# A change to a kernel

A Trainium2 kernel in Tile for eight cores. Each change is traced through the code before it is run; then its result is given, and at the end why.

## The inputs

From the reference program:

~~~python
D_MODEL = 1024
BATCH = 1
SEQ = 1024
DEPTH = 1
SB_HEAD_DIM = 64
SB_WIDTH = D_MODEL // 4
SB_HEADS = SB_WIDTH // SB_HEAD_DIM
SB_BLOCK = 128
DN_HEAD_DIM = 128
DN_WIDTH = D_MODEL // 2
DN_HEADS = DN_WIDTH // DN_HEAD_DIM
DN_CONV = 4
DN_CHUNK = 64
HG_VAL_DIM = 64
HG_KEY_DIM = 64
HG_WIDTH = D_MODEL // 4
HG_HEADS = HG_WIDTH // HG_VAL_DIM
HG_KEY_WIDTH = HG_HEADS * HG_KEY_DIM
HG_CHUNK = 16
D_MIX = SB_WIDTH + DN_WIDTH + HG_WIDTH
SPLIT_SIZES = (SB_WIDTH, SB_WIDTH, SB_WIDTH,
               3 * DN_WIDTH, DN_WIDTH, DN_HEADS, DN_HEADS,
               HG_KEY_WIDTH, HG_KEY_WIDTH, HG_WIDTH, HG_WIDTH)
D_IN_PROJ = sum(SPLIT_SIZES)
D_FF = -(-8 * D_MODEL // (3 * 256)) * 256
EPS = 1e-6
kernel_name = "hybrid_sb_gdn_hgrn2_trunk"
_drawn_inputs = setup_float32
def setup_float32(seed: int = 0) -> dict:
    key = jax.random.key(0)
    ks = jax.random.split(key, 20)
    f32 = jnp.float32
    def gain(k, shape):
        return 1.0 + 0.02 * jax.random.normal(k, shape, f32)
    dt = jnp.exp(jax.random.uniform(ks[6], (DEPTH, DN_HEADS), f32, math.log(1e-3), math.log(1e-1)))
    return {
        "x": jax.random.normal(ks[0], (BATCH, SEQ, D_MODEL), f32),
        "norm1": gain(ks[1], (DEPTH, D_MODEL)),
        "w_in": jax.random.normal(ks[2], (DEPTH, D_MODEL, D_IN_PROJ), f32) * D_MODEL ** -0.5,
        "sb_gain": gain(ks[3], (DEPTH, SB_HEAD_DIM)),
        "dn_conv": jax.random.normal(ks[4], (DEPTH, DN_CONV, 3 * DN_WIDTH), f32) * DN_CONV ** -0.5,
        "dn_a_log": jnp.log(jax.random.uniform(ks[5], (DEPTH, DN_HEADS), f32, 1.0, 16.0)),
        "dn_dt_bias": dt + jnp.log(-jnp.expm1(-dt)),
        "dn_gain": gain(ks[7], (DEPTH, DN_HEAD_DIM)),
        "hg_lb_logits": 0.1 * jax.random.normal(ks[8], (DEPTH, HG_KEY_WIDTH), f32),
        "hg_gain": gain(ks[9], (DEPTH, HG_VAL_DIM)),
        "w_out": jax.random.normal(ks[10], (DEPTH, D_MIX, D_MODEL), f32) * D_MIX ** -0.5,
        "norm2": gain(ks[11], (DEPTH, D_MODEL)),
        "w_gate": jax.random.normal(ks[12], (DEPTH, D_MODEL, D_FF), f32) * D_MODEL ** -0.5,
        "w_up": jax.random.normal(ks[13], (DEPTH, D_MODEL, D_FF), f32) * D_MODEL ** -0.5,
        "w_down": jax.random.normal(ks[14], (DEPTH, D_FF, D_MODEL), f32) * D_FF ** -0.5,
        "final_norm": gain(ks[15], (D_MODEL,)),
    }
def setup_float32(seed=0):
    import zlib
    import numpy as np
    out = dict(_drawn_inputs(seed))
    spreads = {}
    factors = {'norm1': 3.024,
     'sb_gain': 5.097,
     'dn_gain': 7.365,
     'hg_gain': 8.0,
     'norm2': 4.456,
     'final_norm': 2.861}
    for name, (base, spread) in spreads.items():
        noise = np.random.default_rng([zlib.crc32(name.encode()), seed]).standard_normal(out[name].shape)
        drawn = base * np.exp(spread * noise) if base else spread * noise
        out[name] = __import__('jax').numpy.asarray(drawn.astype(out[name].dtype))
    for name, factor in factors.items():
        out[name] = (out[name] * factor).astype(out[name].dtype)
    return out
def setup_inputs():
    return {k: jnp.asarray(v).astype(jnp.bfloat16) for k, v in setup_float32(0).items()}
~~~

## The kernel

This version passes the check below. Parts that the changes do not touch are left out, as marked.

~~~python
import numpy as np
import ml_dtypes
import concourse.bass as bass
from concourse import mybir
from concourse.kernels.custom_comms.mesh import (
    tile_mesh_allgather_device,
    tile_mesh_alltoall_device,
)
F32 = mybir.dt.float32
BF = mybir.dt.bfloat16
AF = mybir.ActivationFunctionType
OP = mybir.AluOpType
AX = mybir.AxisListType
EPS = 1e-6
LE = "natural_log_exp_and_others"
# ... lines 16 to 22 left out
def _tables():
    i = np.arange(128)
    t = {}
    t["ident"] = np.eye(128)
    t["tri"] = (i[:, None] <= i[None, :]).astype(np.float64)
    t["negm"] = np.where(i[None, :] >= i[:, None], 0.0, -1e30)
    lm = []
    for s in LEVELS:
        m = np.zeros((128, 128))
        blk = i // (2 * s)
        sec = (i // s) % 2
# ... lines 34 to 40 stand in the diff
    for s in LOW:
        if s == 0:
            hm.append((ps[:, None] == a[None, :]).astype(np.float64))
        else:
            hm.append(((ps[:, None] // (2 * s) == a[None, :] // (2 * s)) & ((ps[:, None] // s) % 2 == 0)
                       & ((a[None, :] // s) % 2 == 1)).astype(np.float64))
    t["hmask"] = np.concatenate(hm, 1)
    t["bmask"] = (i[:, None] // 32 == i[None, :] // 32).astype(np.float64)
    return t
def kernel(tc, ins, outs):
    nc = tc.nc
    V, S, G, T, SP = nc.vector, nc.scalar, nc.gpsimd, nc.tensor, nc.sync
    act = S.activation
# ... lines 54 to 58 left out
    st = ExitStack()
    with st:
        pers = st.enter_context(tc.sbuf_pool(name="pers", bufs=1))
        psum = st.enter_context(tc.psum_pool(name="psum", bufs=1))
        def P(shape, dt, name, pool=pers):
            return pool.tile(shape, dt, name=name)
        def pp(dt=F32):
            return psum.tile([128, 512 if dt == F32 else 1024], dt, name="pp", tag="pp", bufs=4)
        def pq(dt=F32):
            return psum.tile([128, 1024 if dt == F32 else 2048], dt, name="pq", tag="pq", bufs=2)
        ident = P([128, 128], BF, "ident")
# ... lines 70 to 73 left out
        d_id = nc.inline_tensor(tabs["ident"].astype(ml_dtypes.bfloat16), name="c_id")
# ... lines 75 to 78 left out
        sbm = cst_b[:, 448:576]
        hmask = cst_b[:, 576:768]
        bmask = cst_b[:, 768:896]
        eps = P([128, 1], F32, "eps")
        V.memset(eps[:], EPS)
        one1 = P([128, 1], BF, "one1")
        V.memset(one1[:], 1.0)
        S.preload_act_table_set(LE)
# ... lines 87 to 91 left out
        send = P([128, 8, 128], BF, "send")
        recv = P([128, 8, 128], BF, "recv")
        gmul = P([128, 8, 128], BF, "gmul")
        n12c = P([128, 16], F32, "n12c")
        n1c, n2c = n12c[:, 0:8], n12c[:, 8:16]
        gains = P([128, 256], BF, "gains")
        ab = ExitStack()
        phAB = ab.enter_context(tc.sbuf_pool(name="phAB", bufs=1))
        hT = P([128, 8, 1024], BF, "hT", phAB)
        w6 = P([128, 8, 448], BF, "w6", phAB)
        wab = P([128, 8, 2], BF, "wab", phAB)
        cvr = P([12, 128], BF, "cvr", phAB)
        scal = P([128, 2], BF, "scal", phAB)
        wz = P([128, 8, 768], BF, "wz", phAB)
        hTo = P([128, 8, 128], BF, "hTo", phAB)
        x_all = P([128, 8, 1024], BF, "x_all", phAB)
        r4 = spid % 4
        sel = spid // 4
        selr = sel * r4
        A = [2824, 3080, 0, 512, 3336, 256]
        B = [1280, 1344, 768, 832, 1792, 1856]
        win_v = w_in[0].rearrange("(k p) c -> p k c", p=128)
        def ldx(n):
            SP.dma_start(out=x_all[:, n, :], in_=x[0, 128 * n:128 * (n + 1), :])
        def ldw(j):
            off = SP.snap(A[j] + 64 * r4 + sel * (B[j] - A[j]) + 64 * selr)
            SP.dma_start(out=w6[:, :, 64 * j:64 * (j + 1)], in_=win_v[:, :, bass.ds(off, 64)])
        S.dma_start(out=ident[:], in_=d_id[:, :])
        S.dma_start(out=n12[0:8, :], in_=ins["norm1"][0, :].rearrange("(k p) -> k p", p=128))
        S.dma_start(out=n12[8:16, :], in_=ins["norm2"][0, :].rearrange("(k p) -> k p", p=128))
# ... lines 122 to 137 left out
        SP.dma_start(out=scal[:, 0:1], in_=ins["dn_a_log"][0:1, bass.ds(r4, 1)].broadcast_to([128, 1]))
        SP.dma_start(out=scal[:, 1:2], in_=ins["dn_dt_bias"][0:1, bass.ds(r4, 1)].broadcast_to([128, 1]))
# ... lines 140 to 151 left out
        for c in range(3):
            cs = slice(512 * c, 512 * c + 512)
# ... lines 154 to 160 left out
        tile_mesh_alltoall_device(tc, recv[:], send[:], replica_groups=GROUP)
        with tc.manual_schedule(engines=ENG):
            _post(nc, tc, dict(locals()))
def norm_scale(E, ss, rstd, n_el):
    act = E["act"]
    act(rstd, ss, AF.Ln, bias=E["eps"][:], scale=1.0 / n_el)
    act(rstd, rstd, AF.Exp, scale=-0.5)
def _phase_a(nc, tc, E, dn, hook):
    V, S, G, T = nc.vector, nc.scalar, nc.gpsimd, nc.tensor
    act, pp, ident = E["act"], E["pp"], E["ident"]
    x_all, hT, w6, wab, n12c, n1c = E["x_all"], E["hT"], E["w6"], E["wab"], E["n12c"], E["n1c"]
    pool = E["apool"]
    pt = pp(BF)
    T.transpose(pt[:, 0:16], E["n12"][:, :], ident[0:16, 0:16])
    V.tensor_copy(n12c[:], pt[:, 0:16])
    bc = lambda n: n1c.unsqueeze(2).broadcast_to([128, 8, n])
    def fold(j):
        sl = w6[:, :, 64 * j:64 * j + 64]
        G.tensor_tensor(sl, sl, bc(64), OP.mult)
    ss = [pool.tile([128, 1], F32, name="ss", tag="ss", bufs=8) for _ in range(8)]
    ptts = {}
# ... lines 182 to 200 stand in the diff
        if 1 <= n < 9:
            norm_scale(E, ss[n - 1][:], ss[n - 1][:], 1024)
            trans(n - 1)
        if n >= 2:
            evac(n - 2)
        if n == 1:
            for j in range(6):
                fold(j)
                if dn and j == 1:
                    G.tensor_tensor(wab[:], wab[:], bc(2), OP.mult)
        if n >= 6:
            hook(n)
    if not dn:
        G.tensor_copy(w6[:, :, 384:448], w6[:, :, 320:384])
def _hto(nc, E):
    G = nc.gpsimd
    gpid = G.partition_id()
    G.tensor_tensor(E["hTo"][:], E["hT"][:, :, bass.ds(gpid * 128, 128)],
# ... lines 219 to 234 stand in the diff
    def fin():
# ... lines 236 to 251 stand in the diff
    recv, gmul, w_out_t, x_own, n2c = E["recv"], E["gmul"], E["w_out_t"], E["x_own"], E["n2c"]
    wg_t, wu_t, P = E["wg_t"], E["wu_t"], E["P"]
    phC = E["st"].enter_context(tc.sbuf_pool(name="phC", bufs=1))
    wg2 = P([128, 8, 1280], BF, "wg2", phC)
# ... lines 256 to 259 left out
    for c in range(0, 1280, 512):
        cs, gs = slice(c, min(1280, c + 512)), slice(1536 + c, min(2816, 2048 + c))
# ... lines 262 to 267 left out
    SP.dma_start(out=fin_g[:], in_=ins["final_norm"].rearrange("(a c) -> a c", a=1).broadcast_to([128, 1024]))
    mix = P([128, 8, 128], BF, "mix", phC)
    mixT = P([128, 8, 128], BF, "mixT", phC)
    ptt = pp(BF)
    for h in range(2):
        ks = slice(4 * h, 4 * h + 4)
        V.tensor_tensor(mix[:, ks, :], recv[:, ks, :], gmul[:, ks, :], OP.mult)
# ... lines 275 to 283 left out
        ps = pp()
# ... lines 285 to 311 left out
    for c in range(6):
# ... lines 313 to 322 left out
        sg = phC.tile([128, 512], F32, name="sg", tag="sg", bufs=2)
# ... lines 324 to 334 left out
    for hf in range(2):
        cs = slice(512 * hf, 512 * hf + 512)
        for j in range(22):
            T.matmul(dps[:, cs], ffT[:, j, :], wd_t[:, j, cs], start=j == 0, stop=j == 21)
        V.tensor_tensor(x2[:, cs], dps[:, cs], x1[:, cs], OP.add)
        act(junk2[:, cs], x2[:, cs], AF.Square, accum_out=ss3[:, hf:hf + 1])
    V.tensor_tensor(ss3[:, 2:3], ss3[:, 0:1], ss3[:, 1:2], OP.add)
    norm_scale(E, ss3[:, 2:3], ss3[:, 3:4], 1024)
    fin = P([128, 1024], BF, "fin", phC)
    V.scalar_tensor_tensor(fin[:], x2[:], ss3[:, 3:4], fin_g[:], OP.mult, OP.mult)
    every = w_out_t
    tile_mesh_allgather_device(tc, every[:], fin[:], "R p c -> S p R c", replica_groups=GROUP)
    ov = E["out"][0].rearrange("(r p) c -> p r c", p=128)
    for r in range(8):
        (SP if r % 2 == 0 else S).dma_start(out=ov[:, r, :], in_=every[:, r, :])
def _sb_hg(nc, tc, E):
    V, S, G, T = nc.vector, nc.scalar, nc.gpsimd, nc.tensor
    act = S.activation
    pp, pq = E["pp"], E["pq"]
    hT, w6, ident, identf = E["hT"], E["w6"], E["ident"], E["identf"]
    sbm, hmask, bmask, eps = E["sbm"], E["hmask"], E["bmask"], E["eps"]
    send = E["send"]
    with tc.sbuf_pool(name="shp", bufs=1) as pool, tc.manual_schedule(engines=ENG):
        def P(shape, dt, name):
# ... lines 359 to 402 stand in the diff
            for n in range(4):
                for k in range(8):
# ... lines 405 to 410 stand in the diff
        V.tensor_tensor(d[:].rearrange("p (c t) -> p c t", t=128), last.broadcast_to([128, 4, 128]), bc, OP.subtract)
# ... lines 412 to 426 stand in the diff
            e = pool.tile([128, 512], BF, name="e", tag="e", bufs=3)
            ev = e[:].rearrange("p (b h s) -> p b h s", h=2, s=s)
            t = P([128, 512], BF, "lv%d" % s)
            tv = t[:].rearrange("p (b h s) -> p b h s", h=2, s=s)
            qv = qq[:].rearrange("p (b h s) -> p b h s", h=2, s=s)
            kv = kk_[:].rearrange("p (b h s) -> p b h s", h=2, s=s)
# ... lines 433 to 438 stand in the diff
                V.tensor_tensor(dv[:, :, 1, :], bv[:, :, 1, :], mid, OP.subtract)
# ... lines 440 to 460 stand in the diff
        V.tensor_copy(St[0][:], kvp[0:64, 0:64])
        G.tensor_copy(Sbf[0:64, 1, :], St[0][:])
        for c in range(1, 4):
# ... lines 464 to 471 stand in the diff
        for c in range(3):
# ... lines 473 to 489 stand in the diff
                for j in range(3):
                    s = LOW[3 * g3 + j]
                    for c in range(4):
                        for a in range(4):
                            ts = slice(128 * c + 32 * a, 128 * c + 32 * a + 32)
                            if s == 0:
                                l_, r_ = kk_[r, ts], qq[r, ts]
                            else:
                                l_ = r_ = lv[s, "flat"][r, ts]
                            T.matmul(lo[32 * a:32 * a + 32, 128 * j + 32 * c:128 * j + 32 * c + 32], l_, r_,
                                     start=True, stop=True)
                V.tensor_tensor(prod[:, 3 * g3:3 * g3 + 3, :].rearrange("p l (c t) -> p l c t", c=4),
# ... lines 502 to 507 stand in the diff
            V.tensor_tensor(ST[:, 4 * hh:4 * hh + 4, :].rearrange("p c (a t) -> p c a t", a=4),
                            red[:, 0:128].rearrange("p (c t) -> p c t", c=4).unsqueeze(2).broadcast_to([128, 4, 4, 32]),
                            bmask.rearrange("p (a t) -> p a t", a=4).unsqueeze(1).broadcast_to([128, 4, 4, 32]), OP.mult)
            act(ST[0:64, 4 * hh:4 * hh + 4, 64:128], hi[0:64, 0:256].rearrange("p (c t) -> p c t", c=4), AF.Copy)
# ... lines 512 to 586 stand in the diff
    pp, pq = E["pp"], E["pq"]
    hT, w6, wab, cvr, scal = E["hT"], E["w6"], E["wab"], E["cvr"], E["scal"]
    ident, tri, negm, lmask, eps, one1 = (E[k] for k in ("ident", "tri", "negm", "lmask", "eps", "one1"))
    send = E["send"]
    with tc.sbuf_pool(name="dnp", bufs=1) as pool, tc.manual_schedule(engines=ENG):
        def P(shape, dt, name, tag=None):
            return pool.tile(shape, dt, name=name, tag=tag or name)
        E["apool"] = pool
        pre = [P([128, 1032], BF, "pre%d" % j) for j in range(3)]
        for j in range(3):
            G.memset(pre[j][:, 0:3], 0.0)
        slot = {1: 0, 0: 1, 2: 2}
        def proj(j, half, eng, step):
            ps = pp()
            for k in range(8):
                T.matmul(ps[:], w6[:, k, 128 * slot[j]:128 * slot[j] + 128], hT[:, k, 512 * half:512 * half + 512],
                         start=k == 0, stop=k == 7)
                if k % step == step - 1 and k < 7:
                    yield
            dst = pre[j][:, 3 + 512 * half:3 + 512 * half + 512]
            if eng is V:
                V.tensor_copy(dst, ps[:])
            else:
                act(dst, ps[:], AF.Copy)
        pk0 = proj(1, 0, S, 2)
        _phase_a(nc, tc, E, True, lambda n: next(pk0, None))
        run = lambda gen: [None for _ in gen]
        pt = pp(BF)
        T.transpose(pt[:, 0:12], cvr[:, :], ident[0:12, 0:12])
        cw = P([128, 12], F32, "cw")
        V.tensor_copy(cw[:], pt[:, 0:12])
        dg = P([128, 12, 128], BF, "dg")
        abp = pp()
# ... lines 620 to 626 stand in the diff
        sc32 = P([128, 2], F32, "sc32")
        V.tensor_copy(sc32[:], scal[:])
        xa = P([128, 8], F32, "xa")
        V.tensor_scalar(xa[:], abv[:, 0, :], sc32[:, 1:2], None, OP.add)
        ea = P([128, 8], F32, "ea")
        V.scalar_tensor_tensor(ea[:], xa[:], -1.0, xa[:], OP.mult, OP.min)
        act(ea[:], ea[:], AF.Exp)
        act(ea[:], ea[:], AF.Ln, bias=1.0)
        act(sc32[:, 0:1], sc32[:, 0:1], AF.Exp)
        beta = P([128, 8], F32, "beta")
        act(beta[:], abv[:, 1, :], AF.Exp, scale=-1.0)
        V.tensor_scalar(sc32[:, 0:1], sc32[:, 0:1], -1.0, None, OP.mult)
        V.scalar_tensor_tensor(ea[:], xa[:], 0.0, ea[:], OP.max, OP.add)
# ... lines 640 to 642 left out
        G.tensor_copy(grow[:], gg[:].unsqueeze(2).broadcast_to([128, 8, 128]))
        for j in (2, 0):
            for t in range(4):
                c = 4 * j + t
                G.tensor_tensor(dg[:, c, :], ident[:], cw[:, c:c + 1].broadcast_to([128, 128]), OP.mult)
        V.tensor_scalar(beta[:], beta[:], 1.0, None, OP.add)
# ... lines 649 to 651 left out
        idb = ident[:].unsqueeze(1).broadcast_to([128, 8, 128])
# ... lines 653 to 655 left out
        G.memset(mh[:], -0.5)
        Qz = [P([128, 8, 128], BF, "Qz%d" % i) for i in range(4)]
        for i in range(4):
            G.memset(Qz[i][:], 0.0)
        sil = P([128, 2, 1024], BF, "sil")
        sst = P([128, 16], F32, "sst")
        def conv(j, half, step=4):
            ps = pp()
            for t in range(4):
                T.matmul(ps[:], dg[:, 4 * j + t, :], pre[j][:, 512 * half + t:512 * half + t + 512], start=t == 0, stop=t == 3)
                if t % step == step - 1 and t < 3:
                    yield
            cs = slice(512 * half, 512 * half + 512)
            if j == 0:
                act(sil[:, j, cs], ps[:], AF.Silu)
            else:
                sgk = pool.tile([128, 512], F32, name="sgk", tag="sgk", bufs=2)
                act(sgk[:], ps[:], AF.Exp, scale=-1.0)
                act(sgk[:], sgk[:], AF.Ln, bias=1.0)
# ... lines 675 to 681 stand in the diff
                V.tensor_tensor(sq[:, cs], sil[:, j, cs], sil[:, j, cs], OP.mult)
                for c in range(4):
                    n = 4 * half + c
# ... lines 685 to 698 stand in the diff
                V.scalar_tensor_tensor(Em[:, n, :], rowb[:, 128 * n:128 * n + 128], gc[:, n:n + 1], negm,
                                       OP.subtract, OP.min)
            act(Em[:, 4 * h:4 * h + 4, :], Em[:, 4 * h:4 * h + 4, :], AF.Exp)
        erow = P([128, 1024], BF, "erow")
        act(erow[:], rowb[:], AF.Exp)
        sumsq(1)
# ... lines 705 to 710 left out
        G.tensor_tensor(rk[:], ssk, mh[:], OP.pow)
# ... lines 712 to 714 left out
        V.tensor_tensor(kds[:], glast[:], gc[:], OP.subtract)
        cd = P([128, 8], F32, "cd")
        act(cd[:], glast[:], AF.Exp)
        egc = P([128, 8], F32, "egc")
        act(egc[:], gc[:], AF.Exp)
        act(kds[:], kds[:], AF.Exp)
        S.preload_act_table_set("silu_and_others")
        XP, YP = pq(), pq()
        for g in range(2):
            T.matmul(XP[:, 512 * g:512 * g + 512], ident[:], X[:, 4 * g:4 * g + 4, :], start=True, stop=False,
                     skip_group_check=True)
        N = P([128, 8, 128], BF, "N")
        for g in range(2):
            ps = pp()
            for c in range(4):
                n = 4 * g + c
                kc = sil[:, 1, 128 * n:128 * n + 128]
                T.matmul(ps[:, 128 * c:128 * c + 128], kc, kc, start=True, stop=True)
            for c in range(4):
# ... lines 734 to 741 stand in the diff
        V.tensor_scalar(egc[:], egc[:], -1.0, None, OP.mult)
        irk = P([128, 8], F32, "irk")
        V.tensor_tensor(irk[:], ssk, rk[:], OP.mult)
# ... lines 745 to 747 left out
        def level(li, g):
            s = LEVELS[li]
            Q = Qz[li % 4]
            v1 = lambda t, n, h: t[:, n, :].rearrange("p (b h s) -> p b h s", h=2, s=s)[:, :, h, :]
            v4 = lambda t, h: t[:, 4 * g:4 * g + 4, :].rearrange("p n (b h s) -> p (n b) h s", h=2, s=s)[:, :, h, :]
            pv = lambda t, n, h: t[:, 128 * n:128 * n + 128].rearrange("p (b h s) -> p b h s", h=2, s=s)[:, :, h, :]
            pv4 = lambda t, h: t[:, 512 * g:512 * g + 512].rearrange("p (b h s) -> p b h s", h=2, s=s)[:, :, h, :]
            q1 = pp()
            for c in range(4):
                n = 4 * g + c
                T.matmul(q1[:, 64 * c:64 * c + 64].rearrange("p (b s) -> p b s", s=s), N[:, n, :], v1(X, n, 0),
                         start=True, stop=True)
            msk = lmask[:, 64 * li:64 * li + 64]
            if s == 64:
                V.tensor_tensor(v4(Q, 0), q1[:, 0:256].rearrange("p (n s) -> p n s", n=4),
                                msk.unsqueeze(1).broadcast_to([128, 4, 64]), OP.mult)
            else:
                V.tensor_tensor(Q[:, 4 * g:4 * g + 4, :].rearrange("p n (b h s) -> p n b h s", h=2, s=s)[:, :, :, 0, :],
                                q1[:, 0:256].rearrange("p (n b s) -> p n b s", n=4, s=s),
                                msk.rearrange("p (b s) -> p b s", s=s).unsqueeze(1).broadcast_to([128, 4, 64 // s, s]),
                                OP.mult)
            yield
            if li < 6:
                for n in range(4 * g, 4 * g + 4):
                    T.matmul(pv(XP, n, 0), Y[:, n, :], v1(Q, n, 0), start=False, stop=False, skip_group_check=True)
                act(v4(X, 0), pv4(XP, 0), AF.Copy)
            for n in range(4 * g, 4 * g + 4):
                T.matmul(pv(YP, n, 1), Q[:, n, :], v1(Y, n, 1), start=False, stop=False, skip_group_check=True)
            if g == 1:
                act(v4(Y, 1), pv4(YP, 1), AF.Copy)
            else:
                V.tensor_copy(v4(Y, 1), pv4(YP, 1))
# ... lines 780 to 812 left out
        qdec = P([128, 8, 128], BF, "qdec", "dg")
        def fills():
# ... lines 815 to 818 left out
            G.tensor_tensor(VK[:, :, 0:128], Vt[:], b8(irk[:]), OP.mult)
            for half in range(2):
                yield from proj(0, half, S, 4)
                yield
            for half in range(2):
                yield from conv(0, half, 2)
                yield
            sumsq(0)
            yield
            G.tensor_tensor(qdec[:], sil[:, 0, :].rearrange("p (n c) -> p n c", n=8),
# ... lines 829 to 833 left out
        fl = fills()
        for li in range(7):
            lg = [level(li, g) for g in range(2)]
            next(lg[0])
# ... lines 838 to 849 stand in the diff
        UW = P([128, 8, 256], BF, "UW", "g4")
        PT = P([128, 8, 128], BF, "PT", "pre0")
        RT = P([128, 8, 128], BF, "RT", "pre1")
        def uw(n):
            ps = pp()
            T.matmul(ps[:, 0:256], Y[:, n, :], VK[:, n, :], start=True, stop=True)
            act(UW[:, n, :], ps[:, 0:256], AF.Copy, scale=brk[:, n:n + 1])
        def prt(n):
            ps = pp()
            T.matmul(ps[:, 0:256], UW[:, n, 128:256], KA[:, n, :], start=True, stop=True)
            V.tensor_copy(PT[:, n, :], ps[:, 0:128])
            V.tensor_tensor(RT[:, n, :], ps[:, 128:256], qdec[:, n, :], OP.add)
# ... lines 862 to 866 left out
        S.preload_act_table_set(LE)
        Sf = [P([128, 128], F32, "Sf%d" % i) for i in range(2)]
        Sb = P([128, 8, 128], BF, "Sb", "pre2")
        OPS = pq()
        sso = P([128, 8], F32, "sso")
# ... lines 872 to 874 left out
        for n in range(8):
            oc = slice(128 * n, 128 * n + 128)
            if n < 7:
                ps = pp()
                T.matmul(ps[:, 0:128], KA[:, n, 0:128], UW[:, n, 0:128], start=True, stop=n == 0)
                if n > 0:
                    T.matmul(ps[:, 0:128], PT[:, n, :], Sb[:, n, :], start=False, stop=True)
                    V.scalar_tensor_tensor(Sb[:, n + 1, :], Sf[(n + 1) % 2][:], cd[:, n:n + 1], ps[:, 0:128], OP.mult, OP.add)
                    V.scalar_tensor_tensor(Sf[n % 2][:], Sf[(n + 1) % 2][:], cd[:, n:n + 1], ps[:, 0:128], OP.mult, OP.add)
                else:
                    V.tensor_copy(Sb[:, 1, :], ps[:, 0:128])
                    V.tensor_copy(Sf[0][:], ps[:, 0:128])
            T.matmul(OPS[:, oc], KA[:, n, 128:256], UW[:, n, 0:128], start=True, stop=n == 0)
            if n > 0:
# ... lines 889 to 901 stand in the diff
~~~

## The check

Each version is built for the chip and then run in the instruction-level simulator with its race detector on. The run must end, and the outputs must be finite and agree with the reference within bounds. A version can fail by a data race, a semaphore race, a deadlock, NaN or inf, wrong values, a read of memory that it has not written, or a refusal by the build. The simulator fills memory that was never written with NaN and refuses most reads of bytes that still belong to an earlier tile. Tile gives a tile its slot at its first write; tiles of one tag take their slots in the order in which the code first writes them, while other ready work may be reordered; a deadlock over slots is found when the kernel is built.

## Change 1, to the kernel above

~~~diff
--- before.py
+++ after.py
@@ -34,7 +34,7 @@
         m[(blk[:, None] == blk[None, :]) & (sec[:, None] == 1) & (sec[None, :] == 0)] = -1.0
         lm.append(m[:, sec == 0])
     t["lmask"] = np.concatenate(lm, 1)
-    t["sbm"] = (i[None, :] < i[:, None]).astype(np.float64)
+    t["sbm"] = np.where(i[None, :] < i[:, None], 0.0, -1e30)
     a = np.arange(32)
     ps = i % 32
     hm = []
@@ -182,19 +182,26 @@
     def square(n):
         src = x_all[:, n, :]
         if n in (3, 6):
-            jv = pool.tile([128, 1024], BF, name="jv", tag="jv", bufs=1)
+            jv = pool.tile([128, 1024], BF, name="jv", tag="wT", bufs=2)
             V.scalar_tensor_tensor(jv[:], src, 1.0, src, OP.mult, OP.mult, accum_out=ss[n][:])
         else:
-            junk = pool.tile([128, 1024], BF, name="junk", tag="junk", bufs=1)
+            junk = pool.tile([128, 1024], BF, name="junk", tag="wT", bufs=2)
             act(junk[:], src, AF.Square, accum_out=ss[n][:])
     def trans(n):
         hh = pool.tile([128, 1024], BF, name="hh", tag="hh", bufs=2)
-        V.tensor_scalar(hh[:], x_all[:, n, :], ss[n][:], None, OP.mult)
+        if n in (2, 5):
+            G.tensor_scalar(hh[:], x_all[:, n, :], ss[n][:], None, OP.mult)
+        else:
+            V.tensor_scalar(hh[:], x_all[:, n, :], ss[n][:], None, OP.mult)
         ptts[n] = pp(BF)
         for k in range(8):
             T.transpose(ptts[n][:, 128 * k:128 * k + 128], hh[:, 128 * k:128 * k + 128], ident[:])
     def evac(n):
-        V.tensor_copy(hT[:, :, 128 * n:128 * n + 128], ptts[n][:].rearrange("p (k t) -> p k t", k=8))
+        src = ptts[n][:].rearrange("p (k t) -> p k t", k=8)
+        if n in (4, 7):
+            act(hT[:, :, 128 * n:128 * n + 128], src, AF.Copy)
+        else:
+            V.tensor_copy(hT[:, :, 128 * n:128 * n + 128], src)
     for n in range(10):
         if n < 8:
             square(n)
@@ -219,16 +226,17 @@
                     E["n1c"].unsqueeze(2).broadcast_to([128, 8, 128]), OP.mult)
 def _gate_parts(nc, E):
     V, T = nc.vector, nc.tensor
-    act, pp, hTo, wz, gmul, gains = E["act"], E["pp"], E["hTo"], E["wz"], E["gmul"], E["gains"]
+    act, pq, hTo, wz, gmul, gains = E["act"], E["pq"], E["hTo"], E["wz"], E["gmul"], E["gains"]
     ez = E["apool"].tile([128, 768], F32, name="ez", tag="ez")
     st = {}
     def mm(k):
         if k == 0:
-            st["z"], st["g"] = pp(), pp()
-        T.matmul(st["z"][:, :], hTo[:, k, :], wz[:, k, 0:512], start=k == 0, stop=k == 7)
+            t = pq()
+            st["z"], st["g"] = t[:, 0:512], t[:, 512:1024]
+        T.matmul(st["z"], hTo[:, k, :], wz[:, k, 0:512], start=k == 0, stop=k == 7)
         T.matmul(st["g"][:, 0:256], hTo[:, k, :], wz[:, k, 512:768], start=k == 0, stop=k == 7)
     def acts():
-        act(ez[:, 0:512], st["z"][:], AF.Exp, scale=-1.0)
+        act(ez[:, 0:512], st["z"], AF.Exp, scale=-1.0)
         act(ez[:, 512:768], st["g"][:, 0:256], AF.Exp, scale=-1.0)
         act(ez[:], ez[:], AF.Ln, bias=1.0)
         act(ez[:], ez[:], AF.Exp, scale=-1.0)
@@ -236,16 +244,10 @@
         V.tensor_copy(gmul[:, 0:4, 0:64], gains[:, 0:64].unsqueeze(1).broadcast_to([128, 4, 64]))
         V.tensor_tensor(gmul[:, 0:4, 64:128], ez[:, 512:768].rearrange("p (h c) -> p h c", h=4),
                         gains[:, 64:128].unsqueeze(1).broadcast_to([128, 4, 64]), OP.mult)
-        V.tensor_tensor(ez[:, 0:512], st["z"][:], ez[:, 0:512], OP.mult)
+        V.tensor_tensor(ez[:, 0:512], st["z"], ez[:, 0:512], OP.mult)
         V.tensor_tensor(gmul[:, 4:8, :], ez[:, 0:512].rearrange("p (h c) -> p h c", h=4),
                         gains[:, 128:256].unsqueeze(1).broadcast_to([128, 4, 128]), OP.mult)
     return mm, acts, fin
-def _gates(nc, E):
-    mm, acts, fin = _gate_parts(nc, E)
-    for k in range(8):
-        mm(k)
-    acts()
-    fin()
 def _post(nc, tc, E):
     V, S, G, T, SP = nc.vector, nc.scalar, nc.gpsimd, nc.tensor, nc.sync
     act, pp, pq, ident, ins = E["act"], E["pp"], E["pq"], E["ident"], E["ins"]
@@ -359,44 +361,107 @@
             return pool.tile(shape, dt, name=name)
         f512 = lambda nm: pool.tile([128, 512], F32, name=nm, tag="f512", bufs=4)
         E["apool"] = pool
-        _phase_a(nc, tc, E, False, lambda n: None)
+        zer = P([128, 1], F32, "zer")
+        V.memset(zer[:], 0.0)
+        sbq = P([128, 512], BF, "sbq")
+        kk = P([128, 1024], BF, "kk")
+        early = {}
+        def sq_mm(hh, k):
+            if k == 0 and hh == 0:
+                early["sq"] = pp()
+            T.matmul(early["sq"][64 * hh:64 * hh + 64, :], w6[:, k, 128:192], hT[:, k, 512 * hh:512 * hh + 512],
+                     start=k == 0, stop=k == 7)
+            if k == 7:
+                act(sbq[64 * hh:64 * hh + 64, :], early["sq"][64 * hh:64 * hh + 64, :], AF.Copy)
+        def kk_mm(half, k):
+            if k == 0:
+                early["kk"] = pp()
+            T.matmul(early["kk"][:], w6[:, k, 320:448], hT[:, k, 512 * half:512 * half + 512], start=k == 0, stop=k == 7)
+            if k == 7:
+                act(kk[:, 512 * half:512 * half + 512], early["kk"][:], AF.Copy)
+        def hook(n):
+            if n < 8:
+                for k in range(4 * (n - 6), 4 * (n - 5)):
+                    sq_mm(0, k)
+            else:
+                for k in range(4 * (n - 8), 4 * (n - 7)):
+                    kk_mm(0, k)
+        _phase_a(nc, tc, E, False, hook)
         _hto(nc, E)
-        hq_ps, hf_ps, sq_ps = pp(), pp(), pp()
-        for ps, slot in ((hf_ps, 1), (hq_ps, 0), (sq_ps, 2)):
+        S.preload_act_table_set("sigmoid_and_others")
+        kps = {}
+        def zsig(i):
+            hh = i // 4
+            L = 128 * (i + 1)
+            r = slice(64 * hh, 64 * hh + 64)
+            z = pq()
+            qs = sbq[r, 128 * (i % 4):128 * (i % 4) + 128]
+            for c0 in range(0, L, 512):
+                c1 = min(L, c0 + 512)
+                T.matmul(z[:, c0:c1], qs, kk[r, c0:c1], start=True, stop=False, skip_group_check=True)
+            T.matmul(z[:, L - 128:L], ident[:], sbm, start=False, stop=True, skip_group_check=True)
+            kps[i] = P([128, L], F32, "kp%d" % i)
+            act(kps[i][:], z[:, 0:L], AF.Sigmoid, scale=-0.125)
+        wts = {}
+        def scan(i):
+            L = 128 * (i + 1)
+            Pt = pool.tile([128, 1026], F32, name="Pt", tag="Pt", bufs=2)
+            G.memset(Pt[:, L:L + 1], 1.0)
+            V.tensor_tensor_scan(Pt[:, 0:L][:, ::-1], kps[i][:][:, ::-1], zer[:].broadcast_to([128, L]), 1.0,
+                                 OP.mult, OP.add)
+            wts[i] = pool.tile([128, 1024], BF, name="wt", tag="hh", bufs=2)
+            G.tensor_tensor(wts[i][:, 0:L], Pt[:, 1:L + 1], Pt[:, 0:L], OP.subtract)
+        def tr(i):
+            L = 128 * (i + 1)
+            pw = pp(BF)
+            for j in range(i + 1):
+                T.transpose(pw[:, 128 * j:128 * j + 128], wts[i][:, 128 * j:128 * j + 128], ident[:])
+            wT = pool.tile([128, 1024], BF, name="wT", tag="wT", bufs=2)
+            act(wT[:, 0:L], pw[:, 0:L], AF.Copy)
+            wts[i] = wT
+        def pv(i):
+            for j in range(i + 1):
+                T.matmul(obank[:, 64 * i:64 * i + 64], wts[i][:, 128 * j:128 * j + 128], VI[:, j, 0:64],
+                         start=j == 0, stop=j == i)
+        def proj(slot):
+            ps = pp()
             for k in range(8):
                 for hh in range(2):
                     T.matmul(ps[64 * hh:64 * hh + 64, :], w6[:, k, 64 * slot:64 * slot + 64],
                              hT[:, k, 512 * hh:512 * hh + 512], start=k == 0, stop=k == 7)
+            return ps
+        for k in range(8):
+            sq_mm(1, k)
+        zsig(3)
+        for k in range(8):
+            kk_mm(1, k)
+        scan(3)
+        zsig(7)
+        scan(7)
+        hf_ps = proj(1)
+        kk_ = P([128, 512], BF, "kk_")
+        act(kk_[:], hf_ps[:], AF.Sigmoid, scale=-1.0)
+        zsig(6)
+        hq_ps = proj(0)
+        eq = f512("eq")
+        act(eq[:], hq_ps[:], AF.Sigmoid)
+        scan(6)
+        for i in (5, 4, 2, 1, 0):
+            zsig(i)
+        S.preload_act_table_set(LE)
+        qq = P([128, 512], BF, "qq")
+        V.tensor_tensor(qq[:], hq_ps[:], eq[:], OP.mult)
         t1 = f512("t1")
         act(t1[:], hf_ps[:], AF.Abs)
         act(t1[:], t1[:], AF.Exp, scale=-1.0)
         act(t1[:], t1[:], AF.Ln, bias=1.0)
+        scan(5)
         logf = P([128, 512], F32, "logf")
         V.scalar_tensor_tensor(logf[:], hf_ps[:], 0.0, t1[:], OP.min, OP.subtract)
-        eq = f512("eq")
-        act(eq[:], hq_ps[:], AF.Exp, scale=-1.0)
-        act(eq[:], eq[:], AF.Ln, bias=1.0)
-        act(eq[:], eq[:], AF.Exp, scale=-1.0)
-        kd = f512("kd")
-        V.tensor_tensor(kd[:], logf[:], hf_ps[:], OP.subtract)
-        kk_ = P([128, 512], BF, "kk_")
-        act(kk_[:], kd[:], AF.Exp)
-        zer = P([128, 1], F32, "zer")
-        V.memset(zer[:], 0.0)
         b = P([128, 512], F32, "b")
         for c in range(4):
             cs = slice(128 * c, 128 * c + 128)
             V.tensor_tensor_scan(b[:, cs], logf[:, cs], zer[:].broadcast_to([128, 128]), 0.0, OP.add, OP.add)
-        qq = P([128, 512], BF, "qq")
-        V.tensor_tensor(qq[:], hq_ps[:], eq[:], OP.mult)
-        sbq = P([128, 512], BF, "sbq")
-        act(sbq[:], sq_ps[:], AF.Copy)
-        kk = P([128, 1024], BF, "kk")
-        for half in range(2):
-            ps = pp()
-            for k in range(8):
-                T.matmul(ps[:], w6[:, k, 320:448], hT[:, k, 512 * half:512 * half + 512], start=k == 0, stop=k == 7)
-            act(kk[:, 512 * half:512 * half + 512], ps[:], AF.Copy)
         VI = P([128, 8, 128], BF, "VI")
         for g in range(2):
             ps = pp()
@@ -405,6 +470,8 @@
                     T.matmul(ps[:, 128 * n:128 * n + 128], hT[:, k, 128 * (4 * g + n):128 * (4 * g + n) + 128],
                              w6[:, k, 192:320], start=k == 0, stop=k == 7)
             act(VI[:, 4 * g:4 * g + 4, :], ps[:].rearrange("p (n c) -> p n c", n=4), AF.Copy)
+        obank = pq()
+        tr(3)
         bc = b[:].rearrange("p (c t) -> p c t", t=128)
         last = bc[:, :, 127:128]
         d = f512("d")
@@ -412,15 +479,9 @@
         e = pool.tile([128, 512], BF, name="e", tag="e", bufs=3)
         act(e[:], d[:], AF.Exp)
         kend = P([128, 512], BF, "kend")
-        G.tensor_tensor(kend[:], kk_[:], e[:], OP.mult)
-        e = pool.tile([128, 512], BF, name="e", tag="e", bufs=3)
-        act(e[:], b[:], AF.Exp)
-        qdec = P([128, 512], BF, "qdec")
-        G.tensor_tensor(qdec[:], qq[:], e[:], OP.mult)
-        dec = P([128, 4], F32, "dec")
-        act(dec[:].unsqueeze(2), last, AF.Exp)
+        V.tensor_tensor(kend[:], kk_[:], e[:], OP.mult)
         lv = {}
-        for s in (64, 32, 16, 8, 4, 2, 1):
+        def level(s):
             bv = b[:].rearrange("p (b h s) -> p b h s", h=2, s=s)
             nb = 256 // s
             mid = bv[:, :, 0, s - 1:s].broadcast_to([128, nb, s])
@@ -433,6 +494,7 @@
             if s == 1:
                 act(ev[:, :, 1, :], logf[:].rearrange("p (b h s) -> p b h s", h=2, s=1)[:, :, 1, :], AF.Exp)
                 G.tensor_copy(tv[:, :, 0, :], kv[:, :, 0, :])
+                G.tensor_tensor(tv[:, :, 1, :], qv[:, :, 1, :], ev[:, :, 1, :], OP.mult)
             else:
                 d = f512("d")
                 dv = d[:].rearrange("p (b h s) -> p b h s", h=2, s=s)
@@ -440,21 +502,41 @@
                 V.tensor_tensor(dv[:, :, 0, :], mid, bv[:, :, 0, :], OP.subtract)
                 act(e[:], d[:], AF.Exp)
                 G.tensor_tensor(tv[:, :, 0, :], kv[:, :, 0, :], ev[:, :, 0, :], OP.mult)
-            G.tensor_tensor(tv[:, :, 1, :], qv[:, :, 1, :], ev[:, :, 1, :], OP.mult)
+                G.tensor_tensor(tv[:, :, 1, :], qv[:, :, 1, :], ev[:, :, 1, :], OP.mult)
             lv[s] = tv
             lv[s, "flat"] = t
-        _gates(nc, E)
+        level(16)
+        level(8)
+        pv(3)
+        tr(7)
+        level(4)
+        level(2)
+        level(1)
+        e = pool.tile([128, 512], BF, name="e", tag="e", bufs=3)
+        act(e[:], b[:], AF.Exp)
+        qdec = P([128, 512], BF, "qdec")
+        V.tensor_tensor(qdec[:], qq[:], e[:], OP.mult)
+        dec = P([128, 4], F32, "dec")
+        act(dec[:].unsqueeze(2), last, AF.Exp)
+        scan(4)
+        pv(7)
+        tr(6)
+        level(64)
+        level(32)
         ptk = pp(BF)
         for c in range(4):
             T.transpose(ptk[:, 128 * c:128 * c + 128], kend[:, 128 * c:128 * c + 128], ident[:])
         kendT = P([128, 512], BF, "kendT")
         act(kendT[:], ptk[:, 0:512], AF.Copy)
+        pv(6)
         kvp = pp()
         for hh in range(2):
             for c in range(4):
                 T.matmul(kvp[64 * hh:64 * hh + 64, 64 * c:64 * c + 64],
                          kendT[:, 128 * c + 64 * hh:128 * c + 64 * hh + 64], VI[:, 4 * hh + c, 64:128],
                          start=True, stop=True)
+        scan(2)
+        tr(5)
         Sbf = P([128, 8, 64], BF, "Sbf")
         G.memset(Sbf[:], 0.0)
         St = [P([64, 64], F32, "St%d" % i) for i in range(4)]
@@ -464,8 +546,10 @@
             V.scalar_tensor_tensor(St[c][:], St[c - 1][:], dec[0:64, c:c + 1], kvp[0:64, 64 * c:64 * c + 64], OP.mult, OP.add)
             if c < 3:
                 G.tensor_copy(Sbf[0:64, c + 1, :], St[c][:])
+        pv(5)
         shp = pp()
         T.matmul(shp[64:128, 0:64], identf, St[3][:], start=True, stop=True)
+        scan(1)
         Sh = [P([128, 64], F32, "Sh%d" % i) for i in range(4)]
         V.tensor_copy(Sh[0][64:128, :], shp[64:128, 0:64])
         G.tensor_copy(Sbf[64:128, 4, :], Sh[0][64:128, :])
@@ -473,17 +557,11 @@
             V.scalar_tensor_tensor(Sh[c + 1][64:128, :], Sh[c][64:128, :], dec[64:128, c:c + 1],
                                    kvp[64:128, 64 * c:64 * c + 64], OP.mult, OP.add)
             G.tensor_copy(Sbf[64:128, 5 + c, :], Sh[c + 1][64:128, :])
+        scan(0)
+        gmm, gacts, gfin = _gate_parts(nc, E)
         ST = P([128, 8, 128], BF, "ST")
-        sig_pre = []
         for hh in range(2):
             r = slice(64 * hh, 64 * hh + 64)
-            hi = pp()
-            for c in range(4):
-                T.matmul(hi[0:64, 64 * c:64 * c + 64], lv[64][r, c, 0, :], lv[64][r, c, 1, :], start=True, stop=True)
-            for c in range(4):
-                for u in range(2):
-                    T.matmul(hi[64 * u:64 * u + 32, 256 + 32 * c:288 + 32 * c], lv[32][r, 2 * c + u, 0, :],
-                             lv[32][r, 2 * c + u, 1, :], start=True, stop=True)
             prod = pool.tile([128, 6, 128], BF, name="prod", tag="prod", bufs=2)
             for g3 in range(2):
                 lo = pp()
@@ -502,6 +580,19 @@
                                 lo[:, 0:384].rearrange("p (l c t) -> p l c t", l=3, c=4),
                                 hmask[:, 96 * g3:96 * g3 + 96].rearrange("p (l t) -> p l t", l=3).unsqueeze(2)
                                 .broadcast_to([128, 3, 4, 32]), OP.mult)
+            hi = pp()
+            for c in range(4):
+                T.matmul(hi[0:64, 64 * c:64 * c + 64], lv[64][r, c, 0, :], lv[64][r, c, 1, :], start=True, stop=True)
+            for c in range(4):
+                for u in range(2):
+                    T.matmul(hi[64 * u:64 * u + 32, 256 + 32 * c:288 + 32 * c], lv[32][r, 2 * c + u, 0, :],
+                             lv[32][r, 2 * c + u, 1, :], start=True, stop=True)
+            if hh == 0:
+                tr(4)
+                pv(4)
+            else:
+                tr(2)
+                pv(2)
             red = pp()
             for l in range(6):
                 T.matmul(red[:, 0:128], ident[:], prod[:, l, :], start=l == 0, stop=l == 5)
@@ -512,75 +603,28 @@
             for u in range(2):
                 act(ST[64 * u:64 * u + 32, 4 * hh:4 * hh + 4, 64 * u + 32:64 * u + 64],
                     hi[64 * u:64 * u + 32, 256:384].rearrange("p (c t) -> p c t", c=4), AF.Copy)
+        tr(1)
+        pv(1)
+        tr(0)
+        pv(0)
+        for k in range(8):
+            gmm(k)
         ops_ = pp()
         for n in range(8):
             c, hh = n % 4, n // 4
             T.matmul(ops_[:, 64 * n:64 * n + 64], ST[:, n, :], VI[:, n, 64:128], start=True, stop=False)
             T.matmul(ops_[:, 64 * n:64 * n + 64], qdec[:, 128 * c:128 * c + 128], Sbf[:, n, :], start=False, stop=True)
-        hgo = P([128, 512], F32, "hgo")
-        act(hgo[:], ops_[:], AF.Copy)
         ssx = P([128, 16], F32, "ssx")
-        def sumsq(src, lo):
+        for src, lo in ((obank[:, 0:512], 0), (ops_[:], 8)):
             sq = f512("sq")
             act(sq[:], src, AF.Square)
             V.tensor_reduce(ssx[:, lo:lo + 8], sq[:].rearrange("p (n c) -> p n c", n=8), axis=AX.X, op=OP.add)
-        sumsq(hgo[:], 0)
-        obank = pp()
-        tiles = {}
-        sbt = {}
-        def stage_a(i):
-            hh = i // 4
-            L = 128 * (i + 1)
-            r = slice(64 * hh, 64 * hh + 64)
-            z = pq()
-            qs = sbq[r, 128 * (i % 4):128 * (i % 4) + 128]
-            for c0 in range(0, L, 512):
-                c1 = min(L, c0 + 512)
-                T.matmul(z[:, c0:c1], qs, kk[r, c0:c1], start=True, stop=True)
-            kp = pool.tile([128, 1024], F32, name="kp", tag="kp", bufs=2)
-            sg = pool.tile([128, 1024], BF, name="sgm", tag="sgm", bufs=2)
-            act(kp[:, 0:L], z[:, 0:L], AF.Sigmoid, scale=-0.125)
-            act(sg[:, 0:L], z[:, 0:L], AF.Sigmoid, scale=0.125)
-            sbt[i] = (kp, sg)
-        def stage_b(i):
-            L = 128 * (i + 1)
-            kp, sg = sbt[i]
-            dg = slice(L - 128, L)
-            V.scalar_tensor_tensor(kp[:, dg], sbm, 1.0, kp[:, dg], OP.is_lt, OP.max)
-            G.tensor_tensor(sg[:, dg], sg[:, dg], sbm, OP.mult)
-            Pt = pool.tile([128, 1026], BF, name="Pt", tag="Pt", bufs=2)
-            G.memset(Pt[:, L + 1:L + 2], 1.0)
-            V.tensor_tensor_scan(Pt[:, 1:L + 1][:, ::-1], kp[:, 0:L][:, ::-1], zer[:].broadcast_to([128, L]), 1.0,
-                                 OP.mult, OP.add)
-            wt = pool.tile([128, 1024], BF, name="wt", tag="hh", bufs=2)
-            V.tensor_tensor(wt[:, 0:L], sg[:, 0:L], Pt[:, 2:L + 2], OP.mult)
-            pw = pp(BF)
-            for j in range(i + 1):
-                T.transpose(pw[:, 128 * j:128 * j + 128], wt[:, 128 * j:128 * j + 128], ident[:])
-            sbt[i] = pw
-        def stage_c(i):
-            L = 128 * (i + 1)
-            wT = pool.tile([128, 1024], BF, name="wT", tag="wT", bufs=2)
-            act(wT[:, 0:L], sbt[i][:, 0:L], AF.Copy)
-            for j in range(i + 1):
-                T.matmul(obank[:, 64 * i:64 * i + 64], wT[:, 128 * j:128 * j + 128], VI[:, j, 0:64],
-                         start=j == 0, stop=j == i)
-        order = [7, 6, 5, 4, 3, 2, 1, 0]
-        for u in range(10):
-            if u < 8:
-                stage_a(order[u])
-            if u == 7:
-                S.preload_act_table_set(LE)
-            if 1 <= u < 9:
-                stage_b(order[u - 1])
-            if u >= 2:
-                stage_c(order[u - 2])
-        sumsq(obank[:], 8)
-        act(ssx[:], ssx[:], AF.Ln, bias=eps[:], scale=1.0 / 64)
-        act(ssx[:], ssx[:], AF.Exp, scale=-0.5)
-        for src, lo in ((hgo, 0), (obank, 8)):
-            V.tensor_tensor(send[:, :, 64 - 8 * lo:128 - 8 * lo], src[:].rearrange("p (n c) -> p n c", n=8),
+            act(ssx[:, lo:lo + 8], ssx[:, lo:lo + 8], AF.Ln, bias=eps[:], scale=1.0 / 64)
+            act(ssx[:, lo:lo + 8], ssx[:, lo:lo + 8], AF.Exp, scale=-0.5)
+            V.tensor_tensor(send[:, :, 8 * lo:8 * lo + 64], src.rearrange("p (n c) -> p n c", n=8),
                             ssx[:, lo:lo + 8].unsqueeze(2).broadcast_to([128, 8, 64]), OP.mult)
+        gacts()
+        gfin()
 def _dn(nc, tc, E):
     V, S, G, T = nc.vector, nc.scalar, nc.gpsimd, nc.tensor
     act = S.activation
@@ -620,7 +664,7 @@
         for n in range(8):
             for k in range(8):
                 T.matmul(abp[:, 2 * n:2 * n + 2], hT[:, k, 128 * n:128 * n + 128], wab[:, k, :], start=k == 0, stop=k == 7)
-        run(proj(1, 1, S, 8))
+        run(proj(1, 1, V, 8))
         abv = abp[:, 0:16].rearrange("p (n j) -> p j n", j=2)
         for t in range(4):
             V.tensor_scalar(dg[:, 4 + t, :], ident[:], cw[:, 4 + t:5 + t], None, OP.mult)
@@ -675,7 +719,7 @@
                 act(sgk[:], sgk[:], AF.Exp, scale=-1.0)
                 V.tensor_tensor(sil[:, j, cs], ps[:], sgk[:], OP.mult)
         def sumsq(j):
-            sq = pool.tile([128, 1024], BF, name="sq", tag="jv", bufs=1)
+            sq = pool.tile([128, 1024], BF, name="sq", tag="wT", bufs=2)
             sp = pp()
             for half in range(2):
                 cs = slice(512 * half, 512 * half + 512)
@@ -685,14 +729,16 @@
                     T.matmul(sp[:, n:n + 1], sq[:, 128 * n:128 * n + 128], one1[:], start=True, stop=True)
             V.tensor_scalar(sst[:, 8 * j:8 * j + 8], sp[:, 0:8], EPS, None, OP.add)
         run(conv(1, 0))
-        run(conv(1, 1))
         gcp = pp()
         T.matmul(gcp[:, 0:8], tri, gg[:], start=True, stop=True)
         gc = P([128, 8], F32, "gc")
         V.tensor_copy(gc[:], gcp[:, 0:8])
+        run(conv(1, 1))
         rowb = pq()
         for n in range(8):
             T.matmul(rowb[:, 128 * n:128 * n + 128], grow[:, n, :], tri, start=True, stop=True)
+        run(proj(2, 0, S, 8))
+        run(proj(2, 1, S, 8))
         Em = P([128, 8, 128], F32, "Em")
         for h in range(2):
             for n in range(4 * h, 4 * h + 4):
@@ -734,8 +780,6 @@
                 n = 4 * g + c
                 V.scalar_tensor_tensor(N[:, n, :], ps[:, 128 * c:128 * c + 128], brk2[:, n:n + 1], Em[:, n, :],
                                        OP.mult, OP.mult)
-        run(proj(2, 0, S, 8))
-        run(proj(2, 1, S, 8))
         for g in range(2):
             T.matmul(YP[:, 512 * g:512 * g + 512], ident[:], X[:, 4 * g:4 * g + 4, :], start=True, stop=False,
                      skip_group_check=True)
@@ -838,12 +882,14 @@
             next(lg[1])
             if li < 3:
                 next(fl, None)
-            next(fl, None)
+            if li < 6:
+                next(fl, None)
             for g in range(2):
                 next(lg[g], None)
             if li < 3:
                 G.memset(Qz[li % 4][:], 0.0)
-            next(fl, None)
+            if li < 5:
+                next(fl, None)
         run(fl)
         _hto(nc, E)
         gmm, gacts, gfin = _gate_parts(nc, E)
@@ -889,13 +935,14 @@
                 T.matmul(OPS[:, oc], RT[:, n, :], Sb[:, n, :], start=False, stop=True)
             gmm(n)
             act(jk[:], OPS[:, oc], AF.Square, accum_out=sso[:, n:n + 1])
-            if n in (3, 6, 7):
-                lo = {3: 0, 6: 4, 7: 7}[n]
-                ns = slice(lo, n + 1)
+            if n >= 6:
+                lo = {6: 0, 7: 6}[n]
+                hi = {6: 6, 7: 8}[n]
+                ns = slice(lo, hi)
                 V.scalar_tensor_tensor(sso[:, ns], sso[:, ns], 1.0 / 128, ssq[:, ns], OP.mult, OP.add)
                 act(sso[:, ns], sso[:, ns], AF.Ln)
                 act(sso[:, ns], sso[:, ns], AF.Exp, scale=-0.5)
-                V.tensor_tensor(send[:, ns, :], OPS[:, 128 * lo:128 * n + 128].rearrange("p (n c) -> p n c", c=128),
-                                sso[:, ns].unsqueeze(2).broadcast_to([128, n + 1 - lo, 128]), OP.mult)
+                V.tensor_tensor(send[:, ns, :], OPS[:, 128 * lo:128 * hi].rearrange("p (n c) -> p n c", c=128),
+                                sso[:, ns].unsqueeze(2).broadcast_to([128, hi - lo, 128]), OP.mult)
         gacts()
         gfin()
~~~

### Trace

1. Hunks in order.
 - `sbm` becomes a 0/-1e30 additive mask.
 - `square` moves `jv` and `junk` to tag `wT` (bufs=2). `trans` uses GpSimd for n=2 and 5. `evac` uses ScalarE for n=4 and 7.
 - `_gate_parts` takes one `pq` tile in place of two `pp` tiles. `_gates` goes away.
 - `_sb_hg`: `sq_mm` and `kk_mm` run from `hook` inside `_phase_a`. `zsig`, `scan`, `tr` and `pv` replace the three stages. `kp0` to `kp7` become separate tiles, `Pt` becomes F32, and sigmoids replace the exp/ln forms.
 - Levels are reordered, `hi` moves after `lo`, `hgo` goes away, and the output loop is rewritten.
 - `_dn`: engine, order and tag moves, fewer `next(fl)` calls, and `send` slices split at 6.

2. Mask. `T.matmul(z[:, L - 128:L], ident[:], sbm, start=False, ...)` adds `sbm[m, n]` to query m, key n. For n >= m it adds -1e30, and `scale=-0.125` gives the sigmoid a large positive input, so kp is 1. With L=1024 the two `start=True` matmuls fill banks 0 and 1, and the mask lies in columns 896 to 1023 of bank 1, whose bits are set. With L=128 it is all in bank 0. The Trainium skill says a matmul without the first flag adds where the bit is set, so the mask is added.

3. Scan. `Pt[t]` is the product of kp from t to L-1, `Pt[L]` is 1, and `Pt[1:L+1] - Pt[0:L]` is (1-kp[j]) times the later product. A masked kp=1 gives weight 0. This is the old sg times the shifted product. GpSimd takes SBUF operands only here, so PSUM is not touched. The arithmetic is right.

4. Tag `hh`, two slots: do the `wt` tiles lock up? They are written in order 3, 7, 6, 5, 4, 2, 1, 0.
 - wt6 needs `tr(3)`. PE reaches it through `zsig(5..0)` and VI, which need only ScalarE. `pp` then holds hf_ps, two VI tiles and pw, four in all.
 - wt5 needs `tr(7)`, which waits for `pv(3)`. The GpSimd products of levels 16 and 8 queue behind wt5, but three `e` slots cover kend, 16 and 8.
 - wt4 needs `tr(6)`, and wt2 needs `tr(5)`. Both follow closely.
 - wt1 needs `tr(4)`. VectorE may still stand at `scan(0)`, so prod may not have drained lo yet. PE then holds lo, lo, hi and pw4 in four `pp` slots and still reaches `tr(4)`.
 - wt0 needs `tr(2)` in the hh=1 trip, and nothing there waits on GpSimd's later work.
 No cycle appears.

5. `pq`: the z tiles drain by Sigmoid, then `obank` and the gate tile take the two slots. `pp` in phase A at n=8 holds sq, ptts6, ptts7 and the early kk, which is four, with ptts5 drained at n=7. It fits.

6. Early matmuls: are all operands written when the hook runs? At n=6 `evac(4)` has been issued, so `hT` columns 0 to 511 are written. `sq_mm(0, k)` reads `w6[:, k, 128:192]`, loaded by `ldw(2)` and folded at n=1. That is sound.

7. `kk_mm(0, k)` runs at n=8 for k=0..3 and at n=9 for k=4..7. It reads `w6[:, k, 320:448]`. Who writes columns 384 to 447?
 - `ldw(j)` writes `w6[:, :, 64 * j:64 * (j + 1)]`. `A` and `B` have six entries, so j stops at 5 and the last column is 383.
 - `fold(j)` runs for j in 0..5, also ending at 383.
 - The only printed writer is `G.tensor_copy(w6[:, :, 384:448], w6[:, :, 320:384])` under `if not dn:`. It stands after `for n in range(10):`, one indent to the left of `hook(n)`.
 The old code called `kk` matmuls after `_phase_a` returned, behind that copy. Now eight matmuls come before it in code order. Tile derives dependencies from the traced order, so it sees the copy as a write after these reads and makes the copy wait for the matmuls.

8. Consequence. `w6` is [128, 8, 448] in the pool `phAB` and its slot comes from the loads, but bytes of columns 384 to 447 have no write before the read at n=8. Lines 122 to 137 are left out and could hold other loads; no printed line writes these columns before the read. An unfolded load there would still give keys without the `norm1` factor. On printed lines the weights are the fill, NaN, and they are the stationary columns for output rows 64 to 127. `early["kk"]` rows 64 to 127 go into `kk[64:128, 0:512]`, which `zsig(7)` reads with r = 64..127. `kk_mm(1, k)` comes after the copy and is sound.

9. Remaining places. The output loop sends lo=0 (`obank`) to columns 0 to 63 and lo=8 (`ops_`) to 64 to 127, matching the old `64 - 8 * lo` slices with the sources swapped. In `_dn`, n=6 covers 0..5 and n=7 covers 6..7, so all eight slots are sent once. `proj(2, ...)` still precedes the convolution of `pre[2]` as far as printed. `run(fl)` finishes whatever the dropped `next` calls leave.

10. Space: `kp0` to `kp7` add 18432 bytes and `Pt` 4104, against 8192 and 4096 for old kp and sgm, 4096 for junk and jv, and 2048 for hgo. Growth is about 4 KiB; the total cannot be formed from the printed lines.

11. Weighing. No slot cycle was found, so the build should go through. The fault of step 7 is certain on every schedule, since the traced order puts the read ahead of the only printed write. It is met at the first `kk_mm` of the attention cores, before any result. The forecast is a read of never-written SBUF in `w6[:, k, 384:448]`, with NaN following in `kk` if the read itself is let through.

Verdict before the run: it reads memory that it has not written, or goes out of bounds (chance of passing: 4 in 100).

### Result

The version read memory that it had not written, or went out of bounds.

~~~text
concourse.bass_interp.WorkerFailure: Worker process crashed during simulation: 1 (exit code 1), 2 (exit code 1), 3 (exit code 1), 4 (exit code 1)
Worker 1 raised RuntimeError: Attempt to read data for sbuf tensor w6_131 (id: 22) accessed memory that's partially uninitialized
(The other workers' errors are in this exception's `raised`, and on stderr.)
~~~

## Trying a fix

Step 7 found this fault. The partly uninitialized `w6_131` is the tile `w6`: the hook's `kk_mm(0, k)` reads columns 320 to 447, while the copy filling 384 to 447 follows the loop. The copy must come after `fold(5)` and before the hook, so it belongs at `n == 1`.

~~~diff
--- before.py
+++ after.py
@@ -216,8 +216,8 @@
                 if dn and j == 1:
                     G.tensor_tensor(wab[:], wab[:], bc(2), OP.mult)
+            if not dn:
+                G.tensor_copy(w6[:, :, 384:448], w6[:, :, 320:384])
         if n >= 6:
             hook(n)
-    if not dn:
-        G.tensor_copy(w6[:, :, 384:448], w6[:, :, 320:384])
 def _hto(nc, E):
     G = nc.gpsimd
~~~

The copy now follows all six folds at n=1 and precedes the first `kk_mm` at n=8, so both halves of the key weights are written and carry the `norm1` factor. The patch adds no tile and no PSUM use; GpSimd only meets the copy before the `hh` products of n=2 and 5. The build already passed. What remains is a fault in the rewritten attention or gate parts that the early stop hid, such as a race or wrong values. Chance of passing: 85 in 100.

The patched version passed the check.

The run confirms that the read of unwritten memory is gone and that no further fault shows in the check; the patched version was not run on a chip. The patch cures the fault: the copy now feeds all sixteen `kk_mm` matmuls, behind the six folds. It gives up no early matmul and adds the order that the data needs. The place at `n == 1` is one choice and not forced, as the try put it: the hook calls at n=6 and n=7 do not read columns 384 to 447, so any place after `fold(5)` and before the hook call at n=8 would serve. No other printed place needs the same mend.

## Why change 1 failed

Tile orders conflicting accesses as traced, so a copy placed after the reads waits for them instead of feeding them. In the passing kernel the same operand was read after `_phase_a` had returned, so behind the copy.

A chip would be harmed too (not run): leftover SBUF bytes would serve as weights for `kk[64:128, 0:512]`, which `zsig(4)` to `zsig(7)` read.

The trace in hindsight. The forecast was right, and by the real cause. Step 7 decided it, and step 8 followed the unwritten columns into `kk`.

The deciding steps 7 and 8 hold. Recounted: eight early matmuls; `kp0` to `kp7` at 18432 bytes; growth of 4104 bytes in step 10.

Step 8 left open whether lines 122 to 137 load those columns; the message settles that part of the operand was unwritten. Step 9 on `proj(2, ...)` rested on left-out lines, as it said. The failing run reached simulation, and a deadlock over slots is found when the kernel is built, so it bears out the conclusion of step 4 that there is no slot cycle. The patched version passed, so the check found no fault in the rest of the change.

To carry over. When matmuls are hoisted into a hook inside an earlier phase, list the writer of every column of each operand. Check that it is traced before the first hook call that reads those columns, including copies placed after the loop that calls the hook.
